# A change to a kernel

A Trainium2 kernel in raw Bass. Each change is traced through the code before it is run; then its result is given, and at the end why.

## The inputs

From the reference program:

~~~python
D_MODEL = 1024
BATCH = 1
SEQ = 2048
DEPTH = 1
DEC_BATCH = 8
DEC_SEQ = 8
PAST_LEN = 16384
PAGE_SIZE = 128
N_META = 16
HEAD_DIM = 64
ATT_HEADS = D_MODEL // HEAD_DIM
KV_HEADS = ATT_HEADS // 4
GQA_GROUP = ATT_HEADS // KV_HEADS
ATT_WIDTH = ATT_HEADS * HEAD_DIM
KV_WIDTH = KV_HEADS * HEAD_DIM
WINDOW = 128
ATT_SCALE = HEAD_DIM ** -0.5
ML_HEADS = 4
ML_WIDTH = D_MODEL
ML_DHEAD = ML_WIDTH // ML_HEADS
CHUNK = 128
ROPE_THETA = 10000.0
RMS_EPS = 1e-6
IN_WIDTHS = (ATT_WIDTH, KV_WIDTH, KV_WIDTH, ATT_WIDTH, ML_WIDTH, ML_WIDTH, ML_WIDTH, ML_WIDTH, ML_WIDTH, ML_HEADS, ML_HEADS, D_MODEL, D_MODEL)
N_IN = sum(IN_WIDTHS)
F_GATE_OFF = sum(IN_WIDTHS[:10])
kernel_name = "hybrid_swa_sink_mlstm_gated_merge_step"
_drawn_inputs = setup_inputs
def setup_inputs(seed: int = 0) -> dict:
    key = jax.random.key(seed)
    ks = jax.random.split(key, 20)
    f32 = jnp.float32
    x_prompt = jax.random.normal(ks[0], (BATCH, SEQ, D_MODEL), f32)
    x_sample = jax.random.normal(ks[1], (DEC_BATCH, DEC_SEQ, D_MODEL), f32)
    cache_win_k = jax.random.normal(ks[2], (DEPTH, DEC_BATCH, WINDOW, KV_HEADS, HEAD_DIM), f32)
    cache_win_v = jax.random.normal(ks[3], (DEPTH, DEC_BATCH, WINDOW, KV_HEADS, HEAD_DIM), f32)
    cache_meta_k = jax.random.normal(ks[4], (DEPTH, DEC_BATCH, N_META, KV_HEADS, HEAD_DIM), f32)
    cache_meta_v = jax.random.normal(ks[5], (DEPTH, DEC_BATCH, N_META, KV_HEADS, HEAD_DIM), f32)
    state_C = 0.05 * jax.random.normal(ks[6], (DEPTH, DEC_BATCH, ML_HEADS, ML_DHEAD, ML_DHEAD), f32)
    state_n = 0.1 * jnp.abs(jax.random.normal(ks[7], (DEPTH, DEC_BATCH, ML_HEADS, ML_DHEAD), f32))
    state_m = jax.random.normal(ks[8], (DEPTH, DEC_BATCH, ML_HEADS), f32)
    meta_tokens = jax.random.normal(ks[9], (N_META, D_MODEL), f32)
    g_pre = 1.0 + 0.05 * jax.random.normal(ks[10], (DEPTH, D_MODEL), f32)
    w_in = jax.random.normal(ks[11], (DEPTH, D_MODEL, N_IN), f32) * (D_MODEL ** -0.5)
    b_in = 0.02 * jax.random.normal(ks[12], (DEPTH, N_IN), f32)
    b_in = b_in.at[:, F_GATE_OFF:F_GATE_OFF + ML_HEADS].add(jnp.linspace(3.0, 6.0, ML_HEADS, dtype=f32))
    sinks = 0.5 * jax.random.normal(ks[13], (DEPTH, ATT_HEADS), f32)
    w_pa = jax.random.normal(ks[14], (DEPTH, ATT_WIDTH, D_MODEL), f32) * (ATT_WIDTH ** -0.5)
    w_pb = jax.random.normal(ks[15], (DEPTH, ML_WIDTH, D_MODEL), f32) * (ML_WIDTH ** -0.5)
    w_out = jax.random.normal(ks[16], (DEPTH, D_MODEL, D_MODEL), f32) * (D_MODEL ** -0.5)
    g_post = 1.0 + 0.05 * jax.random.normal(ks[17], (DEPTH, D_MODEL), f32)
    return {"x_prompt": x_prompt, "x_sample": x_sample,
            "cache_win_k": cache_win_k, "cache_win_v": cache_win_v,
            "cache_meta_k": cache_meta_k, "cache_meta_v": cache_meta_v,
            "state_C": state_C, "state_n": state_n, "state_m": state_m,
            "meta_tokens": meta_tokens, "g_pre": g_pre, "w_in": w_in, "b_in": b_in, "sinks": sinks,
            "w_pa": w_pa, "w_pb": w_pb, "w_out": w_out, "g_post": g_post}
def setup_inputs(seed=0):
    import zlib
    import numpy as np
    out = dict(_drawn_inputs(seed))
    spreads = {}
    factors = {'sinks': 8.0}
    for name, (base, spread) in spreads.items():
        noise = np.random.default_rng([zlib.crc32(name.encode()), seed]).standard_normal(out[name].shape)
        drawn = base * np.exp(spread * noise) if base else spread * noise
        out[name] = __import__('jax').numpy.asarray(drawn.astype(out[name].dtype))
    for name, factor in factors.items():
        out[name] = (out[name] * factor).astype(out[name].dtype)
    return out
~~~

## The kernel

This version passes the check below. Parts that the changes do not touch are left out, as marked.

~~~python
from contextlib import ExitStack
import numpy as np
import concourse.bass as bass
from concourse import mybir
F32 = mybir.dt.float32
F32R = mybir.dt.float32r
ACT = mybir.ActivationFunctionType
ALU = mybir.AluOpType
AX_X = mybir.AxisListType.X
P = 128
D = 1024
KT = D // P
# ... lines 13 to 20 left out
KVH = 4
# ... lines 22 to 28 left out
NT = NPT + 1
# ... lines 30 to 261 left out
def attention(nc, k):
# ... lines 263 to 266 left out
    with ExitStack() as ctx:
# ... lines 268 to 332 left out
        S = k.scan
# ... lines 334 to 350 left out
        y_out, kv_out = k.at_y_out, k.at_kv_out
        kvo_ready, setup = sem("kvo_ready"), sem("setup")
        smp_pe, smp_dve, smp_act = sem("smp_pe"), sem("smp_dve"), sem("smp_act")
        waited = sem("waited")
# ... lines 355 to 413 left out
        def _(sp):
# ... lines 415 to 495 left out
            def slot(a, t, m, u, half):
                if m == KVH * NT - 3:
                    sp.wait_ge(pair_out[1], 32 * (NPT // 2 + 1))
                    sp.dma_start(k.h_raw[:, 0].rearrange("p j n -> p (j n)"), k.l_bias[0:1].to_broadcast([P, D])).then_inc(k.first_bias_in, 16)
                if m == KVH * NT - 1:
                    sp.wait_ge(proj_a, m + 1)
                    for e in range(EARLY - KH, EARLY):
                        load_early(e)
                    for v in range(EARLY, RING):
                        sp.dma_start(staged_unit(k, v), unit_source(k, v).rearrange("p (i n) -> p i n", i=2)).then_inc(k.staged_in, 16)
                if t == 0 and a + 1 < KVH:
                    sp.wait_ge(z_ready, m + 1)
                    sp.wait_ge(qkv_ready, m + 1)
                    load_bias(a + 1)
                if t == 9 and a + 1 < KVH:
                    load_cache(a + 1)
                if t == 0 and a + 1 < KVH:
                    for c in range(STG):
                        load_chunk(sp, k, k.AT[a] + 5 + c)
                if t == (14 if a == 0 else 3) and a + 1 < KVH:
                    load_chunk(sp, k, k.AT[a] + 5 + STG)
                if a + 1 == KVH and t == 1:
                    sp.wait_ge(proj_a, NT * a)
                    sp.wait_ge(proj_b, NT * a)
                    for e in range(4):
                        load_early(e)
                if not is_first(m, 1):
                    prev = (a - 1, NPT) if isinstance(t, int) and t == 0 else (a, t - 1)
                    sp.wait_ge(y_ready, m)
                    sp.dma_start(y_dram(*prev), yt[:, 1 - u]).then_inc(y_out[1 - u], 16)
                if isinstance(t, int) and t == 0:
                    sp.wait_ge(kvo_ready, 4 * a + 2)
                    for j, (om, osm) in enumerate(((k.o_p_mk, k.o_s_wk), (k.o_p_mv, k.o_s_wv))):
                        sp.dma_start(om[0, 0, :, a], kvo[0:NMETA, 0, j]).then_inc(kv_out, 16)
                        for b in range(NB):
                            sp.dma_start(osm[0, b, WIN - DT:, a], kvo[S0 + DT * b:S0 + DT * (b + 1), 0, j]).then_inc(kv_out, 16)
                if a == 0 and t + 5 < NT:
                    load_x(t + 5)
                    load_xt(t + 5)
                if a == 0 and t + 2 < NT:
                    store_split(t + 2)
                if a == 0 and t + 3 < NT:
                    store_h(t + 3)
                if a == 1 and t == 14:
                    sp.wait_ge(rows_ready, 2)
                    sp.dma_start(k.rows_t, rows[:, :, :]).then_inc(scan_out, 16)
                    sp.wait_ge(scan_dve, 29)
                    sp.dma_start(k.o_p_m.rearrange("a b h -> (a b) h"), m0[0:1, :, NT], allow_slow_non_contiguous=True).then_inc(scan_out, 16)
                    sp.dma_start(k.o_s_m[0], S["mout"][S0:P:DT, :]).then_inc(scan_out, 16)
                if isinstance(t, int) and t == NPT:
                    sp.wait_ge(kvo_ready, 4 * a + 4)
                    for j, o in enumerate((k.o_p_wk, k.o_p_wv)):
                        sp.dma_start(o[0, 0, :, a], kvo[:, 1, j]).then_inc(kv_out, 16)
                if m == NT - 1:
                    sp.wait_ge(h_out[0], 16 * (NT // 2 + 1))
                    sp.wait_ge(h_out[1], 16 * (NT // 2))
                    sp.wait_ge(k.h_lo_ready, NT)
                    load_pair(1, 0)
                    load_pair(1, 1)
                i, x = pair_of(m)
                if i and x == 2:
                    store_pair(i, 1)
                if i and x == 3:
                    store_pair(i, 0)
                    load_pair(i + 1, 1)
                if 0 < i < NPT // 2 and x == 4:
                    load_pair(i + 1, 0)
                for c in difs(m):
                    store_dif(c)
                for c in difs(m + 1):
                    load_dif(c)
                if KVH * NT - NT < m < KVH * NT - 3:
                    for e in early_units(m):
                        if e + 4 < EARLY - KH:
                            sp.wait_ge(k.lower_done, e + 1)
                            load_early(e + 4)
            all_steps(KVH, slot)
            sp.wait_ge(y_ready, last_m + 1)
            sp.dma_start(y_dram(KVH - 1, NPT), yt[:, last_m % 2]).then_inc(y_out[last_m % 2], 16)
            for q in range(4, 6):
                sp.wait_ge(k.prod, q - 3)
                load_operand(sp, k, q)
# ... lines 578 to 585 stand in the diff
        def _(pool):
            nc.gpsimd.memset(eps[:, :], EPS).then_inc(eps_set, 1)
            nc.gpsimd.memset(k.ones[:, :], 1.0).then_inc(ones_set, 1)
            nc.gpsimd.memset(va[:, :, :, :], 0.0).then_inc(setup, 1)
            nc.gpsimd.memset(vbc[:, :, :], 0.0).then_inc(setup, 1)
            nc.gpsimd.memset(kt[:, :, :, :], 0.0).then_inc(setup, 1)
            for name, src in (("csum", k.c_csum), ("sel", k.c_sel), ("seqrow", k.c_seqrow), ("reset", k.c_reset),
                              ("seqcol", k.c_seqcol), ("smb", k.state_m[0]), ("srow", k.state_n[0].rearrange("b h d -> (b h) d"))):
                pool.dma_start(S[name][:], src).then_inc(scan_in, 16)
            pool.wait_ge(setup, 3)
            pool.wait_ge(ones_set, 1)
            pool.wait_ge(k.h_hi_ready, 1)
            for j in range(0, KT, 2):
                q = nc.gpsimd.tensor_tensor(k.h_lo[:, 0, j:j + 2], k.h_raw[:, 0, j:j + 2], k.h_hi[:, 0, j:j + 2].bitcast(F32), ALU.subtract)
                q.then_inc(first_lo if j + 2 < KT else k.h_lo_ready, 1)
            pool_split_h(nc, k, 1, 1, None)
            def keep_v(a, t, m, u):
                G = nc.gpsimd
                pool.wait_ge(qkv_ready, m + 1)
                if not is_first(m, 1):
                    pool.wait_ge(o_done, m)
                if t in (0, NPT):
                    if t == 0 and a:
                        pool.wait_ge(kv_out, 16 * a * (2 * NB + 4))
                        pool.wait_ge(smp_pe, PE_N * a)
                    G.tensor_tensor(kvo[:, t // NPT, 1, :], qkv[:, VC:ZC], k.ones[:, 0:HD], ALU.mult).then_inc(kvo_ready, 1)
                lower, upper, one = qkv[0:HD, VC:ZC], qkv[HD:P, VC:ZC], k.ones[:, 0:HD]
                s0 = 3 * m + a + (1 if t else 0)
                G.tensor_tensor(vbc[0:HD, u, :], lower, one[0:HD], ALU.mult)
                G.tensor_tensor(va[0:HD, 1 - u, 0, :], lower, one[0:HD], ALU.mult).then_inc(v_step, 1)
                pool.wait_ge(v_step, s0 + 1)
                G.tensor_tensor(vbc[HD:P, 1 - u, :], upper, one[HD:P], ALU.mult).then_inc(v_step, 1)
                pool.wait_ge(v_step, s0 + 2)
                G.tensor_tensor(va[0:HD, u, 1, :], upper, one[HD:P], ALU.mult).then_inc(v_step, 1)
                pool.wait_ge(v_step, s0 + 3)
                if t == 0:
                    G.tensor_tensor(va[HD:HD + NMETA].rearrange("p a b n -> p (a b) n"),
                                    qkv[0:NMETA, VC:ZC].unsqueeze(1).to_broadcast([NMETA, 4, HD]),
                                    one[0:NMETA].unsqueeze(1).to_broadcast([NMETA, 4, HD]), ALU.mult).then_inc(v_step, 1)
                    pool.wait_ge(v_step, s0 + 4)
                pool.sem_inc(v_ready, 1)
            keep_v(0, 0, 0, 0)
            def slot(a, t, m, u, half):
                last = isinstance(t, int) and t == NPT
                tile0 = isinstance(t, int) and t == 0
                if m + 2 < NT:
                    pool_split_h(nc, k, m + 2, u, (proj_a, m + 1))
                if tile0 or last:
                    pool.wait_ge(rot_ready, 2 * m + 2)
                    nc.gpsimd.tensor_copy(kvo[:, t // NPT, 0, :], qr[:, u, GRP].rearrange("p a b -> p (a b)")).then_inc(kvo_ready, 1)
                for c in chunk_splits(a, t):
                    pool_split_chunk(nc, k, c)
                if not (last and a == KVH - 1):
                    keep_v(a + 1 if last else a, 0 if last else t + 1, m + 1, 1 - u)
                i, x = pair_of(m)
                if i:
                    operand_sums(i, x)
                for c in difs(m):
                    differences(c)
                for e in early_units(m):
                    pool.wait_ge(k.upper_done, e + 1)
                    for j in range(0, KH, 2):
                        q = nc.gpsimd.tensor_tensor(early_part(e, 1)[:, j:j + 2], early_place(e)[:, j:j + 2],
                                                    early_part(e, 0)[:, j:j + 2].bitcast(F32), ALU.subtract)
                    q.then_inc(k.lower_done, 1)
            def operand_sums(i, x):
                G, odd, even = nc.gpsimd, k.h_raw[:, 0], k.h_raw[:, 1]
                n, first = 8 * (i - 1), i > NPT // 2
                def halves(out, at, a, b, op):
                    for j in range(0, KH, 2):
                        G.tensor_tensor(out[:, at + j:at + j + 2], a[:, j:j + 2], b[:, j:j + 2], op).then_inc(pair_step, 1)
                if x == 0:
                    pool.wait_ge(pair_in[1], 16 * i)
                    halves(even, KH, even[:, 0:KH], even[:, KH:KT], ALU.add)
                    if not first:
                        pool.wait_ge(pair_in[0], 16 * i)
                        pool.wait_ge(pair_step, n + 2)
                        halves(even, 0, odd[:, 0:KH], even[:, 0:KH], ALU.subtract)
                elif x == 1 and not first:
                    pool.wait_ge(pair_step, n + 4)
# ... lines 666 to 833 left out
        def _(dve):
# ... lines 835 to 918 left out
            def slot(a, t, m, u, half):
# ... lines 920 to 993 left out
                if not is_first(m, 2):
                    dve.wait_ge(y_out[u], 16 * half)
# ... lines 996 to 1479 left out
    before = v - 2 * NW if v - 2 * NW >= TAIL else v - NW
    if v >= TAIL and v - 2 * NW < TAIL:
        before = v - NW if v < TAIL + NW else None
# ... lines 1483 to 1504 left out
def stream(nc, k):
    with ExitStack() as ctx:
# ... lines 1507 to 1576 left out
        y_out = [sem("y_out0"), sem("y_out1")]
# ... lines 1578 to 1690 left out
        def _(sp):
# ... lines 1692 to 1695 left out
            def load_unit(v):
# ... lines 1697 to 1703 left out
                if v == TAIL + NW:
                    sp.wait_ge(state_out, 16 * (MH + 2))
                    sp.wait_ge(cs_out, 16 * NB * MH)
                    for i in range(2):
                        sp.wait_ge(y_out[i], 16 * N_TILES // 2)
# ... lines 1709 to 1726 left out
            def store_y(n):
                sp.wait_ge(yt_ready, n + 1)
                j = KT + JD * (n // NT)
                sp.dma_start(k.y_t[n % NT, :, j:j + JD, :], yt[:, n % 2]).then_inc(y_out[n % 2], 16)
# ... lines 1731 to 1804 left out
            for q in range(-4, Q_ALL + 8):
# ... lines 1806 to 1814 left out
                    continue
                s, x = q // N_PROD, q % N_PROD
                if x == N_PROD - 3 and s + 1 in STREAMED and s in STREAMED or q == N_PROD * PA + 12:
                    new = s + 1
                    sp.wait_ge(c11_ready, N_ITEM * (new if s in STREAMED else s))
                    load_bias(new)
                g = begun(q + 6)
                if g is not None and g // N_ITEM in (PA, PB) and g % N_ITEM == 0:
                    if g // N_ITEM == PA:
                        sp.wait_ge(state_out, 16 * (MH + 2))
                        sp.wait_ge(cs_out, 16 * NB * MH)
                        for i in range(2):
                            sp.wait_ge(y_out[i], 16 * N_TILES // 2)
                    load_e(g, 0)
                g = begun(q)
                if g is not None and (g // N_ITEM in (PA, PB) and g % N_ITEM or g == N_ITEM * OUT):
                    load_e(g, 0)
                g = ended(q - 1, 0)
                if g is not None and g // N_ITEM in STORING:
                    store(g, 0)
                mixers_of(q)
                g = ended(q - 2, 1)
                if g is not None and g // N_ITEM in STORING:
                    store(g, 1)
                g = begun(q - 2)
                if g is not None and not is_single(g) and g // N_ITEM in (PA, PB):
                    load_e(g, 1)
                if q == N_PROD * OUT + 3:
                    sp.wait_ge(merged[0], N_ITEM)
                    sp.dma_start(gpost, k.g_post.to_broadcast([P, D])).then_inc(gpost_in, 16)
                g = ended(q - 3, 0)
                if g is not None and g // N_ITEM == OUT:
                    store(g, 0)
                g = begun(q - 5)
                if g is not None and g > N_ITEM * OUT:
                    load_e(g, 0)
                g = ended(q - 5, 1)
                if g is not None and g // N_ITEM == OUT:
                    store(g, 1)
                g = begun(q - 7)
                if g is not None and g > N_ITEM * OUT:
                    load_e(g, 1)
            sp.wait_ge(out_done[0], 16 * N_ITEM)
            sp.wait_ge(out_done[1], 16 * (N_ITEM - 1))
            sp.wait_ge(c_out[2], 16 * len(STORING))
            sp.wait_ge(c_out[0], 16 * len(STORING) * (N_ITEM - 1))
            for i in (1, 3):
                sp.wait_ge(c_out[i], 16 * len(STORING) * (N_ITEM - 1) // 2)
            sp.wait_ge(shift_out, 32)
            sp.wait_ge(k.at_kv_out, 16 * KVH * (2 * NB + 4))
        @block.gpsimd
        def _(pool):
            G = nc.gpsimd
            def lower_unit(v):
                at = slot_of(v)
                pool.wait_ge(k.upper_done, v + 1)
                G.tensor_tensor(unit_half(v, 1), unit_view(v), unit_half(v, 0).bitcast(F32),
                                ALU.subtract).then_inc(k.lower_done, 1)
            def differences(c):
                d, n = dif[c % 2], 4 * (c - DIF_FIRST)
                pool.wait_ge(dif_in[c % 2], 16 * ((c - DIF_FIRST) // 2 + 1))
                G.tensor_tensor(d[:, R11], d[:, R12], d[:, R11], ALU.subtract).then_inc(dif_step, 1)
                pool.wait_ge(dif_step, n + 1)
                G.tensor_tensor(d[:, R12], d[:, R22], d[:, R12], ALU.subtract).then_inc(dif_step, 1)
                pool.wait_ge(dif_step, n + 2)
                G.tensor_tensor(d[:, R22], d[:, R22], d[:, R11], ALU.subtract).then_inc(dif_step, 1)
                pool.wait_ge(dif_step, n + 3)
                G.tensor_tensor(d[:, R21], d[:, R21], d[:, R22], ALU.subtract).then_inc(dif_step, 1)
            def load_pa(g, row):
                n = row_turn((PB,), g, row)
                if n > 1:
                    pool.wait_ge(merged[row], n - 1)
                pool.wait_ge(c_out[line_of(g, row)], stored_count(g - 2 * N_ITEM, row))
                pool.dma_start(e[:, 2 + row], k.pa_t[tile_rows(g)[row]]).then_inc(e_in[2 + row], 16)
            def finish(g, row):
                if row >= len(tile_rows(g)):
                    return
                if row_turn((PB,), g, row) < N_ITEM - row:
                    load_pa(g + 1, row)
            G.memset(eps, EPS).then_inc(eps_set, 1)
            for v in LOWERS_AT[-3]:
                if not lower_by_dve(v):
                    lower_unit(v)
            G.memset(qz[:, :], 0.0).then_inc(qz_clear, 1)
            for q in range(Q_ALL + 8):
                for row in range(2):
                    g = ended(q - 1 - 2 * row, row)
                    if g is not None and g // N_ITEM == PB:
                        finish(g, row)
                if q == N_PROD * PB:
                    for row in range(2):
                        load_pa(N_ITEM * PB + row, 0 if row == 0 else 1)
                for v in LOWERS_AT.get(q, ()):
                    if not lower_by_dve(v):
                        lower_unit(v)
                if q in DIF_NOW:
                    differences(DIF_NOW[q])
        @block.scalar
        def _(act):
            A = nc.scalar
            def split_operand(q):
                s, i, j = place(q)
                g = N_ITEM * s + i
                if s in STREAMED:
                    return
                if sum_count(g, j) is not None:
                    act.wait_ge(sums_ready, sum_count(g, j))
                else:
                    wait_raw(act, g)
                if q >= NA:
                    act.wait_ge(prod, q - NA + 1)
                A.activation(k.a_all[:, 0, q % NA], operand(q), ACT.Copy, scale=-1.0 if negated(q) else 1.0).then_inc(a_hi, 1)
            def load_dif(c):
                if c - DIF_FIRST >= 2:
                    act.wait_ge(dif_out[c % 2], 16 * ((c - DIF_FIRST) // 2))
                elif c % 2:
                    act.wait_ge(c_out[2], 16)
                else:
                    act.wait_ge(c11_ready, N_ITEM)
                src = k.l_blocks[c // (2 * KH), :, :, c % (2 * KH) * TQ:(c % (2 * KH) + 1) * TQ].rearrange("b p n -> p b n")
                act.dma_start(dif[c % 2], src).then_inc(dif_in[c % 2], 16)
            def store_dif(c):
                act.wait_ge(dif_step, 4 * (c - DIF_FIRST + 1))
                act.dma_start(k.difs_t[c // (2 * KH), :, :, c % (2 * KH) * TQ:(c % (2 * KH) + 1) * TQ].rearrange("b p n -> p b n"),
                              dif[c % 2]).then_inc(dif_out[c % 2], 16)
            def upper_unit(v):
                if v < RING:
                    act.wait_ge(k.staged_in, 16 * KH)
                else:
                    act.wait_ge(unit_in[waiting_slot(v)], unit_landed(v))
                if v == RING:
                    wait_unit(act, RING - 1)
                if unit_free(v):
                    act.wait_ge(prod, unit_free(v))
                A.activation(unit_half(v, 0), unit_view(v), ACT.Copy).then_inc(k.upper_done, 1)
            def gate(g, row):
                wait_whole(act, g, row)
                at = line_of(g, row)
                A.activation(c[:, at, 0:D], c[:, at, 0:D], ACT.Tanh, scale=0.5).then_inc(tanh_done[row], 1)
            def mean_square(g, row):
                n = tile_rows(g)[row] + 1
                wait_whole(act, g, row)
                if n == 1:
                    act.wait_ge(merged[1], N_ITEM - 1)
                    act.wait_ge(eps_set, 1)
                else:
                    act.wait_ge(ss_ready, n - 1)
                if turn_before(n - 1) is not None:
                    act.wait_ge(sd_ready, turn_before(n - 1) + 1)
                A.activation(junk, c[:, line_of(g, row), 0:D], ACT.Square, accum_out=ss[:, row:row + 1]).then_inc(ss_ready, 1)
                act.wait_ge(ss_ready, n)
                if turn_before(n - 1) is not None:
                    act.wait_ge(rstd_ready, turn_before(n - 1) + 1)
                A.activation(sd[:, row:row + 1], ss[:, row:row + 1], ACT.Sqrt, bias=eps, scale=1.0 / D).then_inc(sd_ready, 1)
            def evict_mt(g, row):
                n = tile_rows(g)[row]
                act.wait_ge(mt_tr, n + 1)
                if n == 0:
                    act.wait_ge(c11_ready, N_ITEM * PB)
                    act.wait_ge(c12_ready, N_ITEM * PB)
                for j in range(2):
                    if n:
                        act.wait_ge(mt_out[j], 16 * n)
                    A.activation(mt[:, j * KH:(j + 1) * KH, :], bank_t[j][:, :].rearrange("p (j n) -> p j n", n=P),
                                 ACT.Copy, scale=0.5).then_inc(mt_ready, 1)
                for j in range(2):
                    act.wait_ge(mt_ready, 2 * n + j + 1)
                    act.dma_start(k.m_t[n, :, j * KH:(j + 1) * KH], mt[:, j * KH:(j + 1) * KH]).then_inc(mt_out[j], 16)
# ... lines 1983 to 1988 stand in the diff
                        act.wait_ge(y_out[i], 16 * N_TILES // 2)
                if x > 1:
                    before = summed_item(x - 2)
                    act.wait_ge(a_lo, split_count(first_product(before)) + (N_SINGLE if is_single(before) else N_PAIR))
                if s == OUT:
                    for i in range(2):
                        act.wait_ge(mt_out[i], 16 * (t + n))
                src = {PA: k.y_t[t:t + n, :, 0:KT], PB: k.y_t[t:t + n, :, KT:2 * KT], OUT: k.m_t[t:t + n]}[s]
                act.dma_start(raw[:, x % 2, 0:n], src.rearrange("a p j n -> p a j n")).then_inc(raw_in[x % 2], 16)
            def mixer_first(q):
                n = SCORE.get(q - 1)
                if n is not None:
                    act.wait_ge(wlog_ready, n + 1)
                    A.activation(wexp[:, :], wexp[:, :], ACT.Exp).then_inc(wexp_ready, 1)
                n = TURN.get(q - 1)
                if n is None:
                    return
                h, t = n // NT, n % NT
                act.wait_ge(qk_tr, n + 1)
                if n:
                    act.wait_ge(s_done, n)
                    act.wait_ge(qat_ready, n)
                A.activation(qkt[:, :, :], p_t[:, :].rearrange("p (j c) -> p j c", c=P), ACT.Copy).then_inc(qkt_ready, 1)
                if n:
                    act.wait_ge(u_done, updates_by(n - 1))
                    if n % NT == 1:
                        act.wait_ge(kwz_ready, NB // 2 * (h + 1))
                        act.wait_ge(um_done, h + 1)
                wait_qk(act, n)
                A.activation(kw[:, :], c[:, line(n), MD:2 * MD], ACT.Copy, scale=k.wl_col[:, h, t:t + 1]).then_inc(kw_ready, 1)
                if t == 0:
                    act.wait_ge(const_in[1], 16)
                    act.wait_ge(kw_ready, n + 1)
                    if h:
                        act.wait_ge(us_done, JD * NB * h)
                    for b in range(NB // 2):
                        A.activation(kwz[:, b, :], kw[:, :], ACT.Copy, scale=seqpair[:, b:b + 1]).then_inc(kwz_ready, 1)
            def mixer_second(q):
                n = TURN.get(q - 1)
                if n is not None:
                    wait_ov(act, n)
                    act.wait_ge(z_in[n % 2], 16 * (n // 2 + 1))
                    if n:
                        act.wait_ge(y_ready, n)
                    A.activation(to[:, :], c[:, line(n), 2 * MD:3 * MD], ACT.Tanh, scale=0.5)
                    A.activation(tz[:, :], z[:, n % 2], ACT.Tanh, scale=0.5).then_inc(tanh_ready, 1)
                n = SCORE.get(q - 1)
                if n:
                    transposed_y(n - 1)
                if q - 1 == mixed_at(N_TILES - 1) + 2:
                    transposed_y(N_TILES - 1)
            def transposed_y(n):
                act.wait_ge(y_tr, n + 1)
                if n >= 2:
                    act.wait_ge(y_out[n % 2], 16 * (n // 2))
                A.activation(yt[:, n % 2], p_s[:, 0:2 * P].rearrange("p (j c) -> p j c", c=P), ACT.Copy, scale=0.25).then_inc(yt_ready, 1)
            for v in SPLITS_AT[-3]:
                upper_unit(v)
            for q in range(-3, Q_ALL + 8):
                if 0 < q <= Q_ALL:
                    s, i, j = place(q - 1)
                    m = pairs_before(N_ITEM * s + i)
                    if i and j == P1 and s not in STREAMED:
                        act.wait_ge(prod, q)
                        act.wait_ge(c21_ready, m)
                        A.activation(t1[:, :], bank_x[:, :], ACT.Copy).then_inc(t1_ready, 1)
                if q + DIF_LEAD in DIF_NOW:
                    load_dif(DIF_NOW[q + DIF_LEAD])
                if q - DIF_LEAD in DIF_NOW:
                    store_dif(DIF_NOW[q - DIF_LEAD])
                mixer_first(q)
                if q + 3 < Q_ALL:
                    split_operand(q + 3)
                mixer_second(q)
                for row in range(2):
                    g = ended(q - row, row)
                    if g is not None and g // N_ITEM in GATING:
                        gate(g, row)
                    g = ended(q - 2 * row, row)
                    if g is not None and g // N_ITEM == OUT:
# ... lines 2069 to 2515 left out
def hybrid_layer(nc, k):
    with ExitStack() as ctx:
# ... lines 2518 to 2539 left out
        k.at_y_out, k.at_kv_out = [sem("at_y_out0"), sem("at_y_out1")], sem("at_kv_out")
# ... lines 2541 to 2645 left out
~~~

## The check

Each version is built for the chip and then run in the instruction-level simulator with its race detector on. The run must end, and the outputs must be finite and agree with the reference within bounds. A version can fail by a data race, a semaphore race, a deadlock, NaN or inf, wrong values, a read of memory that it has not written, or a refusal by the build. The simulator fills memory that was never written with NaN and refuses most reads of bytes that still belong to an earlier tile.

## Change 1, to the kernel above

~~~diff
--- before.py
+++ after.py
@@ -578,8 +578,6 @@
             sp.wait_ge(k.c12_ready, 1)
             sp.wait_ge(scan_out, 48)
             sp.wait_ge(kv_out, 16 * KVH * (2 * NB + 4))
-            for o in y_out:
-                sp.wait_ge(o, 16 * KVH * NT // 2)
             for i in range(2):
                 sp.wait_ge(dif_out[i], 16 * (DIF_FIRST // 2))
         @block.gpsimd
@@ -1983,6 +1981,8 @@
             def load_raw(g):
                 x, s, t, n = summed_number(g), g // N_ITEM, tile_rows(g)[0], len(tile_rows(g))
                 if g == N_ITEM * PA:
+                    for o in k.at_y_out:
+                        act.wait_ge(o, 16 * KVH * NT // 2)
                     act.wait_ge(state_out, 16 * (MH + 2))
                     act.wait_ge(cs_out, 16 * NB * MH)
                     for i in range(2):
~~~

### Trace

1. Hunk 1 deletes, at the tail of attention's `sp` stream, `for o in y_out: sp.wait_ge(o, 16 * KVH * NT // 2)`. It touches the two semaphores `k.at_y_out`, the SBUF staging tile `yt` of `attention`, and the DRAM tensor behind `y_dram`. Hunk 2 adds the same two waits on the scalar queue inside `stream`'s `load_raw`, under `if g == N_ITEM * PA`, ahead of `act.wait_ge(state_out, ...)`. No shape, tile or increment changes.

2. Is the name live there? `y_out, kv_out = k.at_y_out, k.at_kv_out` in `attention`, and `hybrid_layer` makes `k.at_y_out` as two semaphores in its own scope. They are distinct from `stream`'s local `y_out = [sem("y_out0"), sem("y_out1")]`. The added loop names `k.at_y_out`, so it waits on attention's pair.

3. Can the count be reached? NT = NPT + 1 with SEQ 2048 in tiles of 128, so NPT = 16 and NT = 17. KVH * NT = 68 steps. Slot m stores step m-1 with `.then_inc(y_out[1 - u], 16)`, for m = 1 to 67, and the tail stores m = 67 through `y_out[last_m % 2]`. Each parity gets 34 stores, 544 in all. The wait is 16 * 68 // 2 = 544. It is exact and needs all completions, and all the stores are issued before the sync engine leaves attention. No deadlock comes from it.

4. Does the DRAM read remain ordered? The attention half of y is read by `src = {PA: k.y_t[t:t + n, :, 0:KT], ...}` with `act.dma_start(raw[...])` on the same scalar queue, after the new waits. Later PA items follow in program order on that sequencer, so the 544 still holds for them. PB reads `KT:2 * KT`, and `store_y` writes from column KT on, so neither touches attention's half. The DRAM side is closed by the added loop.

5. The removed waits had a second job: they also proved that the DMA engines had finished reading `yt` in SBUF. What remains for that? During attention the vector engine has `dve.wait_ge(y_out[u], 16 * half)` when `not is_first(m, 2)`. At m = 66 or 67, half is 33, so the threshold is 528, covering the stores up to m = 65. The stores of steps 66 and 67 have no printed waiter left in `attention`.

6. Could another retained wait cover them? After the last `sp.dma_start(y_dram(KVH - 1, NPT), yt[:, last_m % 2])` the sync engine waits on `k.prod`, `k.c12_ready`, `scan_out`, `kv_out` and `dif_out`. None is incremented by a y store. The Trainium skill's page on DMA says that completion is not FIFO per issuing engine, and that only the completion semaphore gives the order. Hence a later load's or another store's count says nothing of these two stores. A block boundary between engines is ordered by instructions, and the printed code gives no DMA completion for it.

7. Who may write those bytes next? `attention` holds its tiles under `with ExitStack() as ctx`, and they are released on leaving. `stream` opens its own `ExitStack` and allocates `e`, `c`, `raw`, `kw`, `kwz`, `qkt`, `wexp`, its own `yt`, and more. The allocation lines are left out, so the exact overlap cannot be calculated. The retained list (`scan_out`, `kv_out`, `dif_out`) is what a hand-over of reused SBUF looks like. `kv_out` in particular is waited both there and again at the end of `stream`, which only makes sense if the first one protects `kvo`'s bytes.

8. How early would a new writer be? The scalar queue meets the new wait only at the first PA item, after mixer and streamed work: `upper_unit`, `G.memset(qz[:, :], 0.0)` and loads on sync all start at or near stream entry. None has a wait on `k.at_y_out`. Any of them whose tile covers attention's `yt` writes with no order to the DMA read of step 67. A race detector sees this whatever the timing.

9. Weighing: values, counts and the DRAM dependency hold. The exposed access is the DMA read of `yt` by the last attention store against the first stream writer in the released space. It depends on unseen addresses, but a buffer-heavy stream phase probably reuses them. A data race is the forecast; a pass is what remains if the bytes are not reused before PA.

Verdict before the run: it fails with a data race (chance of passing: 27 in 100).

### Result

The version failed with a data race.

~~~text
RaceCondition: Single-core race (core 0)
WRITE(mx_qz) without proper synchronization with prior op READ(at_yt) that updates at_y_out1 to 544, but this WRITE only waited on at_y_out1 >= 528. The prior op is SDMA packets on HWDGE queue of SP (qSPDynamicHW) engines 0,1,2,3,4,5,6,7,8,9,10,11,12,13,14,15 (#395 on engine 0).
Prior Instruction I-710 :  SP DMACopy wait:S[at_y_ready]>=68 out=[dt.float32@y_t_set+4195072:[[2048, 128], [1, 256]]] in=[dt.float32@at_yt_set+256:[[512, 128], [1, 256]]] queue=qSPDynamicHW mode=Copy oob_is_err=True cce_op=AluOpType.bypass single_packet=False ant_dge_precooked=True  update:S[at_y_out1]+=16
Current Instruction I-18714 :  PL Memset out=[dt.float32@mx_qz_set:[[1216, 128], [1, 1216]]] mode=Const constant=0  update:S[st_qz_clear]++1
~~~

## Trying a fix

Step 8 found this fault: `mx_qz` is the target of `G.memset(qz[:, :], 0.0)`, and `at_yt` is read by the step-67 store. That store takes `at_y_out1` to 544; step 5's vector wait gives the inherited 528. Pool needs both 544 counts before it writes.

~~~diff
--- before.py
+++ after.py
@@ -1890,4 +1890,6 @@
                 if row_turn((PB,), g, row) < N_ITEM - row:
                     load_pa(g + 1, row)
+            for o in k.at_y_out:
+                pool.wait_ge(o, 16 * KVH * NT // 2)
             G.memset(eps, EPS).then_inc(eps_set, 1)
             for v in LOWERS_AT[-3]:
~~~

Each parity has 34 stores, so 544 is reachable and means that both halves of `yt` have been read before the Pool engine writes `qz`. Standing before the first lowers, the waits also reach users of the Pool engine's later `lower_done` increments. The scalar waits stay for the DRAM read. The remaining risk is another tile over `at_yt`, likely beside `qz`, first written by an engine not ordered behind Pool. Chance of passing: 77 in 100.

The patched version passed the check.

The run confirms that the patched waits clear the reported race; the patched version was not run on a chip. The fault is cured, since the full counts come before `G.memset(qz[:, :], 0.0)`. Standing ahead of `G.memset(eps, EPS)` and the first `lower_unit` calls, they add more order than the message needs. Directly before the `qz` memset is the narrower place, but whether an earlier Pool write also covers `at_yt` rests on left-out allocation lines. The message names `at_y_out1` only, so the try's claim that Pool needs both counts is not shown for `at_y_out0`.

## Why change 1 failed

The rule that decides the case is from the Trainium skill's DMA page: a store's own full completion count shows that the whole store, its read of the source included, is done, and no lower count does. The memset had inherited only 528 of 544. Before the change, the sync engine's tail waited for both full counts, and that version passed, so this memset was ordered after the read; the lines that carry the order from sync to Pool are left out. On a chip the memset could likewise zero `yt` bytes before the store has read them, corrupting that y tile; how often is not run.

The trace in hindsight. The forecast was right. Step 5 decided it with its threshold of 528; steps 6 and 8 then found no other cover and named the memset among the early writers.

Step 6 goes too far in "says nothing of these two stores". Within one ring a later packet's write comes after an earlier packet's read, so a later DMA's full count can show that the read of `yt` is done on the rings which both use; nothing is ordered across engines. For the same reason the "no order" of step 8 is too broad for the loads on sync. The memset is no DMA packet, and the message shows that it had no such cover.

Step 7 claims too much in "which only makes sense if the first one protects `kvo`'s bytes": both waits are on the sync engine for 16 * KVH * (2 * NB + 4), so the second adds nothing after the first, and the pair alone does not prove what the first is for. The inference is not shown false.

Steps 7 and 9 rested on left-out allocation lines; the first result settles that `mx_qz` reuses bytes of `at_yt`. The DRAM order of step 4 is left in place in the patched version, and no message disputes it.

To carry over. When a completion wait on a store is moved later or to another queue, check both sides of the DMA: the later readers and writers of its destination and, where the source's SBUF is used again, the first writer of those bytes on each engine or queue.
